# A change to a kernel

A Trainium2 kernel in raw Bass. Each change is traced through the code before it is run; then its result is given, and at the end why.

## The inputs

From the reference program:

~~~python
D_MODEL = 1024
BATCH = 1
SEQ = 512
DEPTH = 2
CONF_WIDTH = 512
CONF_KERNEL = 31
SC_WIDTH = 512
SC_KERNEL = 3
MLA_HEADS = 8
QK_NOPE = 64
QK_ROPE = 32
V_HEAD = 64
Q_LORA = 384
KV_LORA = 256
MLA_WIDTH = MLA_HEADS * V_HEAD
ROPE_THETA = 10000.0
Q_BLOCK = 128
N_BRANCH = 3
LN_EPS = 1e-5
RMS_EPS = 1e-6
DEEPNORM_ALPHA = (2 * DEPTH) ** 0.25
DEEPNORM_BETA = (8 * DEPTH) ** -0.25
ADA_SCALE = 0.5
IN_SIZES = (2 * CONF_WIDTH, CONF_WIDTH, 3 * SC_WIDTH, SC_WIDTH, Q_LORA, KV_LORA, QK_ROPE, MLA_WIDTH, N_BRANCH * D_MODEL)
D_IN = 2 * CONF_WIDTH + CONF_WIDTH + 3 * SC_WIDTH + SC_WIDTH + Q_LORA + KV_LORA + QK_ROPE + MLA_WIDTH + N_BRANCH * D_MODEL
CTX_LEN = 256
GRID_W = 64
N_MIXERS = 2
EXPAND = 2
D_INNER = EXPAND * D_MODEL
MLSTM_HEADS = 4
MLSTM_HEAD_DIM = D_INNER // MLSTM_HEADS
CHUNK = 64
CONV_K = 3
FOURIER_GROUPS = 8
FOURIER_GROUP_DIM = D_INNER // FOURIER_GROUPS
N_MLSTM_LAYERS = (DEPTH + 1) // 2
N_FOURIER_LAYERS = DEPTH // 2
EPS = 1e-6
H = MLSTM_HEADS
def setup_inputs(seed=0):
    out = dict(first_inputs(seed))
    for name, value in second_inputs(seed + 1).items():
        if name != "x":
            out[name + "_2"] = value
    return out
def setup_inputs(seed=0):
    import zlib
    import numpy as np
    out = dict(_drawn_inputs(seed))
    spreads = {}
    factors = {'b_ada': 8.0,
     'conv_a_w': 2.808,
     'conv_a_b': 8.0,
     'ln_a_g': 8.0,
     'ln_a_b': 8.0,
     'q_norm_g': 8.0,
     'kv_norm_g': 8.0,
     'w_uq': 8.0,
     'w_ukv': 4.372,
     'w_c_out': 4.558,
     'm_conv_b_2': 3.446,
     'm_b_i_2': 8.0}
    for name, (base, spread) in spreads.items():
        noise = np.random.default_rng([zlib.crc32(name.encode()), seed]).standard_normal(out[name].shape)
        drawn = base * np.exp(spread * noise) if base else spread * noise
        out[name] = __import__('jax').numpy.asarray(drawn.astype(out[name].dtype))
    for name, factor in factors.items():
        out[name] = (out[name] * factor).astype(out[name].dtype)
    return out
~~~

## The kernel

This version passes the check below. Parts that the changes do not touch are left out, as marked.

~~~python
from contextlib import ExitStack
import numpy as np
import concourse.bass as bass
from concourse import mybir
F32 = mybir.dt.float32
F32R = mybir.dt.float32r
I32 = mybir.dt.int32
ACT = mybir.ActivationFunctionType
ALU = mybir.AluOpType
AX = mybir.AxisListType.X
D = 1024
KT = D // 128
S = 512
L1 = 2
# ... lines 15 to 17 left out
HEADS, NOPE, ROPE, VH = 8, 64, 32, 64
# ... lines 19 to 22 left out
SM_SCALE = (NOPE + ROPE) ** -0.5
CTX = 256
SEQ = CTX + S
GW = 64
GR = S // GW
E2 = 2 * D
MH = 4
DH = E2 // MH
NC = DH // 128
FG = 8
FD = E2 // FG
HP = S // 2 + 2
EPS = 1e-6
BLK = 1024
RING = 3
U_TMP = (0, 1, 3)
ADA_PARTS = 3 * D // S
PER_LAYER = 87
PER_HEAD_A, PER_HEAD_B = 9, 12
BASE_A = L1 * PER_LAYER
BASE_B = BASE_A + MH * PER_HEAD_A
BASE_F = BASE_B + MH * PER_HEAD_B
NBLOCKS = BASE_F + 32 + 16
# ... lines 46 to 66 left out
        self.n, self.at, self.known = 0, {}, known
# ... lines 68 to 73 left out
    def also(self, *label):
        assert label not in self.at, label
        self.at[label] = self.n
    def when(self, *label):
        return self.known[label] if self.known is not None else 1
def program(nc, io, known):
    ctx = ExitStack()
    with ctx:
        base = (nc.sbuf_base + 63) // 64 * 64
        names = [0]
        def at(offset, shape, dtype=F32):
            names[0] += 1
            return nc.alloc_sbuf_tensor_at(f"t{names[0]}_{offset}", list(shape), dtype, offset=base + offset)
        def sem(name):
            return ctx.enter_context(nc.semaphore(name))
        KB = 1024
        R_H, R_U, R_W = 0, 16 * KB, 48 * KB
        R_ADA, R_L, R_B = 84 * KB, 92 * KB, 122 * KB
        R_T, R_Q, R_V, R_C = 138 * KB, 148 * KB, 180 * KB, 196 * KB
        T = 2 * KB
        x = at(R_H, [128, KT, S])
        uH, uL = at(R_U, [128, KT, S], F32R), at(R_U + 16 * KB, [128, KT, S], F32R)
        w_raw = [at(R_W + 4 * KB * i, [128, BLK]) for i in range(RING)]
        w_hi = [at(R_W + 4 * KB * (RING + i), [128, BLK], F32R) for i in range(RING)]
        w_lo = [at(R_W + 4 * KB * (2 * RING + i), [128, BLK], F32R) for i in range(RING)]
# ... lines 99 to 109 left out
        tmp = [at(R_T + T * i, [128, S]) for i in range(5)]
# ... lines 111 to 119 left out
        ident, mask, ones = (at(R_C + T + 512 * i, [128, 128]) for i in range(3))
# ... lines 121 to 126 left out
        ada = at(o_small + 384, [128, 5, 3 * KT])
        o_small += 384 + 480 + 32
        eps_ln, eps_rms = at(o_small, [128, 1]), at(o_small + 32, [128, 1])
        scale1 = at(o_small + 64, [128, 2, KT])
# ... lines 131 to 135 left out
        banks = [ctx.enter_context(nc.psum_tensor(f"bank{i}", [128, 512], F32)) for i in range(8)]
        x_park = nc.dram_tensor("x_park", [KT, 128, S], F32, kind="Internal").ap()
        pe_done, act_done, dve_done = sem("pe_done"), sem("act_done"), sem("dve_done")
        weights_hi, weights_lo = sem("weights_hi"), sem("weights_lo")
        raw_landed = [sem(f"raw_landed{i}") for i in range(RING)]
        ada_landed = [sem(f"ada_landed{i}") for i in range(2)]
        ada_first_landed = [sem(f"ada_first_landed{i}") for i in range(ADA_PARTS)]
        ada_sums, ada_taken, gate_taken = sem("ada_sums"), sem("ada_taken"), sem("gate_taken")
        consts_landed, pos_landed, x_landed = sem("consts_landed"), sem("pos_landed"), sem("x_landed")
        x_parked, x_back, out_stored = sem("x_parked"), sem("x_back"), sem("out_stored")
# ... lines 146 to 151 stand in the diff
        xm_f = [at((166 + 3 * i) * KB, [128, SEQ]) for i in range(2)]
        xmH, xmL = at(172 * KB, [128, SEQ], F32R), at(175 * KB, [128, SEQ], F32R)
        grid_pad = at(178 * KB, [128, GR + 2, GW + 2])
        line_pad = at(178 * KB + 2688, [128, CTX + 2])
        c_acc = [at((182 + 3 * i) * KB, [128, SEQ]) for i in range(2)]
        gate_w = at(188 * KB, [128, 3 * NC, 128], F32R)
# ... lines 158 to 189 left out
        f_rstd = at(F0 + 16 * KB + 1056, [128, S])
        f_s = [at(F0 + 20 * KB + 1056 + 2 * KB * i, [128, S]) for i in range(2)]
        assert F0 + 24 * KB + 1056 <= R_C + T
        xm_park = nc.dram_tensor("xm_park", [MH, NC, 128, SEQ], F32, kind="Internal").ap()
        xc_park = nc.dram_tensor("xc_park", [MH, NC, 128, S], F32, kind="Internal").ap()
# ... lines 195 to 201 stand in the diff
            A_ORDER += [("x", h + 1, 0)] if h + 1 < MH else []
            A_ORDER += [("q", h, 0), ("q", h, 1), ("k", h, 0), ("k", h, 1)]
            A_ORDER += [("gates", h + 1)] + [("x", h + 1, c) for c in (1, 2, 3)] if h + 1 < MH else []
        AB = {key: BASE_A + i for i, key in enumerate(A_ORDER)}
        def B_Z(h): return BASE_B + PER_HEAD_B * h
        def B_W(h): return BASE_B + PER_HEAD_B * h + 8
# ... lines 208 to 210 left out
        F_BANK = (2, 3, 7)
        V_BANK = (6, 7, 2, 3, 6, 7)
        W_BANK = (0, 1, 6, 7)
        GQ, GK, GV = 0, NC, 2 * NC
        cp, ca, cd = (Count(known and known[i]) for i in range(3))
        p, a, d = cp.mark, ca.mark, cd.mark
        P, A, Dn = cp.when, ca.when, cd.when
        def V(name, l=0, j=0, n=1):
            return vec[:, VEC[name, l] + j:VEC[name, l] + j + n]
        block = ctx.enter_context(nc.Block())
# ... lines 221 to 238 left out
        def _(sp):
# ... lines 240 to 259 left out
            for l in range(L1):
                groups = ADA_PARTS // 2 - (l == L1 - 1)
                with sp.Fori(0, groups) as i:
                    load_two_groups(i, l)
                if l == L1 - 1:
                    load_two_groups(groups, l, ahead=0)
                last = PER_LAYER if l == 0 else NBLOCKS - PER_LAYER - RING
                with sp.Fori(24, last // RING) as i:
                    for r in range(RING):
# ... lines 269 to 279 stand in the diff
            def split_to(n):
                while split[0] < min(n, NBLOCKS):
                    b = split[0]
                    act.wait_ge(raw_landed[b % RING], 16 * (b // RING + 1))
                    if b >= RING:
                        act.wait_ge(pe_done, P("block", b - RING))
                    act.activation(w_hi[b % RING][:], w_raw[b % RING][:], ACT.Copy).then_inc(weights_hi, 1)
                    split[0] += 1
            act.dma_start(tmp[0][:].bitcast(I32), io["positions"].partition_broadcast(128)).then_inc(pos_landed, 16)
# ... lines 289 to 301 left out
            def layer_out(l, j):
                act.wait_ge(dve_done, Dn(l, "x_norm", j))
                act.activation(x[:, j, :], x[:, j, :], ACT.Identity, bias=V("ln_b", l, j), scale=V("ln_g", l, j))\
                    .then_inc(act_done, a(l, "y", j))
            def u_high(l, j):
                act.wait_ge(dve_done, Dn(l, "u", j))
# ... lines 308 to 313 stand in the diff
                        layer_out(l - 1, j)
                        if j:
# ... lines 316 to 489 left out
                for j in range(KT):
# ... lines 491 to 495 left out
                    act.activation(tmp[j % 2][:], banks[j % 2][:], ACT.Copy, scale=ada[:, l, 2 * KT + j:2 * KT + j + 1])\
                        .then_inc(act_done, a(l, "wo", j))
                    split_to(B_O(l) + j + 1 + RING)
                    if j == 0:
                        act.wait_ge(pe_done, P(l, "yb", KT - 1, 2))
                        if l:
                            act.wait_ge(x_parked, 16 * KT)
# ... lines 503 to 508 stand in the diff
                        act.wait_ge(pe_done, P(l, "x_sq", j - 2))
# ... lines 510 to 539 stand in the diff
                b = xm_f[c % 2]
                act.wait_ge(pe_done, P("xm", h, c))
                if h and c == 1:
# ... lines 543 to 549 stand in the diff
                act.wait_ge(act_done, A("xm", h, c))
                act.dma_start(xm_park[h, c], b[:]).then_inc(xm_parked[c % 2], 16)
                split_to(AB["x", h, c] + 1 + RING)
                if n:
# ... lines 554 to 559 stand in the diff
                act.activation(c_sig[:], c_acc[c % 2][:], ACT.Tanh).then_inc(act_done, a("c_tanh", h, c))
                act.wait_ge(dve_done, Dn("xc", h, c))
                act.dma_start(xc_park[h, c], c_acc[c % 2][:, CTX:]).then_inc(xc_parked[c % 2], 16)
                if h:
                    act.wait_ge(pe_done, P("k", h - 1, NC - 1))
                act.activation(xcH[:, c, :], c_acc[c % 2][:], ACT.Copy).then_inc(act_done, a("xcH", h, c))
            xm_evac(0, 0)
            act.wait_ge(dve_done, Dn("gate_w", 0))
# ... lines 568 to 572 left out
            for h in range(MH):
# ... lines 574 to 584 left out
                for e in range(NC):
                    act.wait_ge(pe_done, P("k", h, e))
                    act.activation(kH[:, e, CTX:], banks[e % 2][:], ACT.Copy, scale=DH ** -0.5).then_inc(act_done, a("kH", h, e))
                    act.activation(kH[:, e, 0:CTX], banks[2 + e % 2][:, 0:CTX], ACT.Copy, scale=DH ** -0.5).then_inc(act_done, a("kcH", h, e))
                    if e % 2:
                        split_to(AB["k", h, e // 2] + 1 + RING)
                for i in range(4):
                    act.wait_ge(pe_done, P("scores", h, i))
                    if i:
# ... lines 594 to 600 stand in the diff
                    act.wait_ge(act_done, A("s", h, i))
                    act.dma_start(s_park[h, i], xm_f[1][:]).then_inc(s_parked, 16)
                if h + 1 < MH:
                    xc_evac(h + 1, 0)
                    act.wait_ge(pe_done, P("block", AB["gates", h + 1]))
                    split_to(AB["gates", h + 1] + 1 + RING)
# ... lines 607 to 633 left out
            for h in range(MH):
# ... lines 635 to 706 left out
                if h + 1 < MH:
                    load_xm(h + 1)
                for j in range(KT):
# ... lines 710 to 717 stand in the diff
            act.activation(dft1H[:].rearrange("p k c -> p (k c)"), d_raw[:, 0:512], ACT.Copy).then_inc(act_done, a())
            act.activation(dft2H[:].rearrange("p k c -> p (k c)"), d_raw[:, 512:], ACT.Copy).then_inc(act_done, a("dftH"))
            def fu_evac(g):
                for c in range(2):
# ... lines 722 to 724 left out
                    act.activation(f_uH[:, c, :], banks[c][:], ACT.Copy).then_inc(act_done, a("f_uH", g, c))
# ... lines 726 to 732 left out
            def fz_evac(g):
# ... lines 734 to 743 left out
                for c in range(2):
                    act.wait_ge(dve_done, Dn("fy", g, c))
                    act.activation(fyH[:, 2 * g + c, :], f_s[c][:], ACT.Copy, scale=0.5).then_inc(act_done, a("fyH", g, c))
# ... lines 747 to 752 left out
                if g + 1 < FG:
                    fy_evac(g + 1)
# ... lines 755 to 761 stand in the diff
            act.wait_ge(out_stored, 16 * KT)
        @block.vector
        def _(dve):
            def wd(*label):
                dve.wait_ge(dve_done, Dn(*label) if label else cd.n)
            def wa(*label):
                dve.wait_ge(act_done, A(*label))
            def wp(*label):
                dve.wait_ge(pe_done, P(*label))
            def low(dst, src, hi, *label):
                dve.tensor_tensor(dst, src, hi.bitcast(F32), ALU.subtract).then_inc(dve_done, d(*label))
# ... lines 773 to 829 left out
            def products(block):
                l, at = divmod(block, PER_LAYER)
                while made[0] < 16 * ADA_PARTS * (l + 1):
# ... lines 833 to 843 left out
                    else:
                        dve.wait_ge(ada_sums, made[0] - (l and 1))
                        dve.scalar_tensor_tensor(acc[:], src[:], c, acc[:], ALU.mult, ALU.add).then_inc(ada_sums, 1)
                    made[0] += 1
            wd()
            for part in range(4):
                first_ada_part(part)
# ... lines 851 to 856 stand in the diff
                if l == 0:
                    dve.wait_ge(x_landed, 16 * KT)
                wd()
                dve.tensor_scalar(scale1[:, 0, :], ada[:, l, KT:2 * KT], 1.0, None, ALU.add).then_inc(dve_done, d())
# ... lines 861 to 1067 left out
                for j in range(KT):
# ... lines 1069 to 1074 left out
                    for jj in (j - 1, j):
# ... lines 1076 to 1084 left out
                        dve.tensor_tensor(sig[c][:], sig[c][:], sig[c + 2][:], ALU.add).then_inc(dve_done, d(l, "m", jj))
# ... lines 1086 to 1088 left out
                for which, (bias, _, row) in enumerate(ADA_PAIR[l]):
                    ada_out(row, bias, 0, 3 * KT, 3 * KT * which)
                cd.also("ada_out", l)
                dve.wait_ge(x_back, 16 * KT * (l + 1))
                for j in range(KT):
# ... lines 1094 to 1099 stand in the diff
                        .then_inc(dve_done, d(l, "x_cent", j))
                wa(l, "x_std")
# ... lines 1102 to 1147 stand in the diff
                acc = c_acc[c % 2]
                grid = acc[:, CTX:].rearrange("p (r w) -> p r w", w=GW)
# ... lines 1150 to 1158 stand in the diff
                    if out is line and k == 3 or out is grid and k == 0:
                        dve.tensor_scalar(out, src, w(k), bias, ALU.mult, ALU.add).then_inc(dve_done, d())
                    else:
                        wd()
                        dve.scalar_tensor_tensor(out, src, w(k), out, ALU.mult, ALU.add).then_inc(dve_done, d())
                cd.also("conv", h, c)
# ... lines 1165 to 1172 stand in the diff
                if h:
                    wp("gate_k", h - 1, NC - 1)
                wd()
                for n, src in enumerate((w_hi[b % RING], w_lo[b % RING])):
                    v = src[:, 0:12 * 16].bitcast(F32).rearrange("p (t g) -> p t g", g=16)
                    for k in range(2):
                        o = 64 * n + 32 * k
                        dve.tensor_copy(gate_w[:, :, o:o + 8], v[:, :, 8 * k:8 * k + 8]).then_inc(dve_done, d())
# ... lines 1181 to 1285 left out
            for h in range(MH):
# ... lines 1287 to 1358 left out
                for j in range(KT):
                    wp("out", h, j)
# ... lines 1361 to 1368 stand in the diff
            def fu_parts(g):
                for c in range(2):
                    wa("f_uH", g, c)
                    low(f_uL[:, c, :], banks[c][:], f_uH[:, c, :], "f_uL", g, c)
# ... lines 1373 to 1415 left out
        def _(pe):
            def product(out, wh, wl, xh, xl, start, stop):
                pe.matmul(out, wh, xh, start=start, stop=False)
                pe.matmul(out, wh, xl, start=False, stop=False)
                return pe.matmul(out, wl, xh, start=False, stop=stop)
            def w_at(b, s):
                h, lo = w_hi[b % RING], w_lo[b % RING]
                return h[:, s * 128:(s + 1) * 128], lo[:, s * 128:(s + 1) * 128]
            def chunk(out, tiles, label, ends=()):
                for n, (b, s, xh, xl) in enumerate(tiles):
# ... lines 1426 to 1428 left out
                    mm = product(out, wh, wl, xh, xl, n == 0, n == len(tiles) - 1)
# ... lines 1430 to 1433 left out
                    cp.also("block", tiles[-1][0])
# ... lines 1435 to 1438 left out
            def first_chunks(out, b, labels, ready):
                for k in range(KT):
                    pe.wait_ge(dve_done, ready(k))
                    for n, bank in enumerate(out):
# ... lines 1443 to 1445 left out
                        mm = product(bank[:], wh, wl, uH[:, k, :], uL[:, k, :], k == 0, k == KT - 1)
# ... lines 1447 to 1449 left out
            def ada_columns(part, sums, taken):
                for which, acc in enumerate(sums):
                    for j in range(4):
                        o = 24 * which + 4 * part + j
                        mm = pe.matmul(banks[7][:, o:o + 1], acc[:, 128 * j:128 * (j + 1)], ones[:, 0:1], start=True, stop=True)
# ... lines 1455 to 1459 left out
            def pair_columns(b):
                l, n = divmod(b, PER_LAYER)
                if l < L1 and n % 12 == 3 and 12 < n < 12 * ADA_PARTS + 12:
# ... lines 1463 to 1465 left out
                        pe.wait_ge(dve_done, Dn("ada_out", 0) if l else Dn("first_gate"))
# ... lines 1467 to 1472 stand in the diff
            for l in range(L1):
                first_chunks([banks[0], banks[1], banks[4]], B_QL(l), [(l, "q_lat", j) for j in range(3)],
                             lambda k: Dn(l, "uL", k))
# ... lines 1476 to 1493 left out
                for h in range(HEADS):
# ... lines 1495 to 1500 left out
                    tiles = [(B_UQ(l) + (3 * h + k) // 8, (3 * h + k) % 8, qnH[:, k, :], qnL[:, k, :]) for k in range(3)]
# ... lines 1502 to 1636 left out
                for q in range(4):
# ... lines 1638 to 1641 left out
                    for c in range(2):
                        jj = 2 * q + c
                        for k in range(3):
# ... lines 1645 to 1651 left out
                            if n >= 5:
                                pe.wait_ge(dve_done, Dn(l, "gy", *divmod(n - 5, 3)))
# ... lines 1654 to 1657 left out
                pe.wait_ge(dve_done, Dn(l, "mL", KT - 1))
                for j in range(KT):
# ... lines 1660 to 1665 stand in the diff
                    pe.wait_ge(dve_done, Dn(l, "r", j))
                    sum_rows(banks[2], x[:, j, :], KT, j, (l, "x_mean_", j))
                cp.also(l, "x_mean")
# ... lines 1669 to 1682 stand in the diff
                pe.wait_ge(weights_lo, b + 1)
                for n, s in enumerate(slots):
                    wh, wl = w_at(b, s)
                    first, last = n == 0, n == len(slots) - 1
                    product(banks[bank][:], wh, wl, *lat(n), first, last)
                    mm = product(banks[2 + bank][:, 0:CTX], wh, wl, *con(n), first, last)
                mm.then_inc(pe_done, p(*label))
                if end:
                    cp.also("block", b)
            def gate(kt, lat, con, label, free):
# ... lines 1693 to 1696 left out
                for n in range(2):
                    pe.matmul(banks[7][:], w, lat[n], start=(first and n == 0), stop=(last and n == 1))
                    mm = pe.matmul(banks[6][:, 0:CTX], w, con[n], start=(first and n == 0), stop=(last and n == 1))
# ... lines 1700 to 1702 left out
            xs = [0]
            def xm(h, c):
                n = xs[0]
                free = []
                if n >= 2:
                    free = [(act_done, A("xm", *divmod(n - 2, NC)))]
                if h and c < 2:
                    free = [(dve_done, Dn("kL", h - 1, 2 + c, 1)) if c else (act_done, A("xm", h - 1, 2))]
                if h and c == 2:
                    free = [(dve_done, Dn("kL", h - 1, 2, 1)), (dve_done, Dn("kL", h - 1, 3, 1))]
                if h and c == 2:
                    free.append((act_done, A("xm", h, 0)))
                b = AB["x", h, c]
                pair(b, range(KT), lambda k: (uH[:, k, :], uL[:, k, :]), lambda k: (cH2[:, k, :], cL2[:, k, :]),
                     c % 2, ("xm", h, c), free, True)
                xs[0] += 1
            def gate_x(h, c):
                free = [(dve_done, Dn("xmL", h, c))]
                if c == 0:
                    free.append((dve_done, Dn("gate_w", h)))
                gate(GV + c, (xmH[:, CTX:], xmL[:, CTX:]), (xmH[:, 0:CTX], xmL[:, 0:CTX]), ("gate_x", h, c), free)
                if c == 0:
                    cp.also("block", AB["gates", h])
            def gate_q(h, e):
                gate(GQ + e, (qH[:, e, :], qL[:, e, :]), (qcH[:], qcL[:]), ("gate_q", h, e), [(dve_done, Dn("qcL", h, e))])
            def gate_k(h, e):
                gate(GK + e, (kH[:, e, CTX:], kL[:, e, CTX:]), (kH[:, e, 0:CTX], kL[:, e, 0:CTX]), ("gate_k", h, e),
                     [(dve_done, Dn("kL", h, e, 1))])
            def projected(name, h, e, free):
# ... lines 1732 to 1755 stand in the diff
                        gate_q(h, NC - 1)
                    else:
                        gate_k(h, e - 1)
                gate_k(h, NC - 1)
                for i in range(4):
                    if h or i:
                        pe.wait_ge(act_done, A("s", *divmod(4 * h + i - 1, 4)))
                    for k in range(NC):
                        qh, ql = qH[:, k, 128 * i:128 * (i + 1)], qL[:, k, 128 * i:128 * (i + 1)]
                        product(banks[4][:], qh, ql, kH[:, k, CTX:], kL[:, k, CTX:], k == 0, k == NC - 1)
                        mm = product(banks[5][:, 0:CTX], qh, ql, kH[:, k, 0:CTX], kL[:, k, 0:CTX], k == 0, k == NC - 1)
# ... lines 1767 to 1786 left out
            for i in range(4):
                for k, rows in enumerate(g_M + g_m):
                    o = 32 * i + 8 * k
                    mm = pe.transpose(banks[4][:, o:o + 8], rows[0:8, CTX + 128 * i:CTX + 128 * (i + 1)], ident[0:8, 0:8])
            mm.then_inc(pe_done, p("cols"))
            for h in range(MH):
# ... lines 1793 to 1853 left out
                for c in range(NC):
                    pe.wait_ge(dve_done, Dn("yL", h, c))
                    for j in range(4):
# ... lines 1857 to 1862 left out
                        mm = product(banks[W_BANK[j]][:], wh, wl, yH[:, c, :], yL[:, c, :], c == 0, c == NC - 1)
                        if c == NC - 1:
                            mm.then_inc(pe_done, p("out", h, j))
                            if j % 2:
                                cp.also("block", b)
                for j in range(4, KT):
                    pe.wait_ge(dve_done, Dn("x2", h, j - 4))
# ... lines 1870 to 1876 stand in the diff
                    u_chunk(banks[c], B_FU(g) + c, ("fu", g, c))
            def st1(g):
                pe.wait_ge(dve_done, Dn("f_uL", g, 1))
                for t in range(4):
                    if g or t >= 3:
                        pe.wait_ge(dve_done, Dn("f_yYL", g, 0) if t == 3 else Dn("f_yYL", g - 1, 3 if t == 0 else t))
                    for k in range(2):
                        mm = product(banks[F_BANK[t % 3]][:, 0:256], f_uH[:, k, 128 * t:128 * (t + 1)], f_uL[:, k, 128 * t:128 * (t + 1)],
                                     dft1H[:, k, :], dft1L[:, k, :], k == 0, k == 1)
                    mm.then_inc(pe_done, p("st1", g, t))
            def st2(g):
# ... lines 1888 to 1890 left out
                for bank, part, table in ((4, 0, 0), (5, 1, 4), (6, 1, 0)):
                    for t in range(4):
                        mm = product(banks[bank][:, 0:HP], f_yH[:, t, 128 * part:128 * (part + 1)], f_yL[:, t, 128 * part:128 * (part + 1)],
# ... lines 1894 to 1912 left out
            for j in range(KT):
                if j >= 2:
# ... lines 1915 to 1921 stand in the diff
def tiles_of(w):
    k, n = w.shape
    return w.reshape(k // 128, 128, n // 128, 128).transpose(2, 0, 1, 3)
def block_of(tiles):
    b = np.zeros((128, BLK), np.float32)
    for i, t in enumerate(tiles):
# ... lines 1928 to 1994 left out
    xm, o, z = (tiles_of(w[:, i * E2:(i + 1) * E2]) for i in range(3))
# ... lines 1996 to 2050 left out
    ada = [w.reshape(KT, 128, ADA_PARTS, S).transpose(2, 0, 1, 3) for w in (*g["w_ada"], *g["w_ada_2"])]
    ada = np.concatenate([a.reshape(-1, 128, S) for a in (ada[0], np.stack([ada[1], ada[3]], axis=1), ada[2])])
# ... lines 2053 to 2071 left out
        io = {n: nc.dram_tensor(n, a.shape, mybir.dt.from_np(a.dtype), kind="ExternalInput").ap() for n, a in arrays.items()}
# ... lines 2073 to 2078 left out
~~~

## The check

Each version is built for the chip and then run in the instruction-level simulator with its race detector on. The run must end, and the outputs must be finite and agree with the reference within bounds. A version can fail by a data race, a semaphore race, a deadlock, NaN or inf, wrong values, a read of memory that it has not written, or a refusal by the build. The simulator fills memory that was never written with NaN and refuses most reads of bytes that still belong to an earlier tile.

## Change 1, to the kernel above

~~~diff
--- before.py
+++ after.py
@@ -146,6 +146,7 @@
         cH2, cL2 = at(84 * KB, [128, KT, CTX], F32R), at(92 * KB, [128, KT, CTX], F32R)
         xcH, xcL = at(100 * KB, [128, NC, SEQ], F32R), at(112 * KB, [128, NC, SEQ], F32R)
         ctx_x = at(100 * KB, [128, KT, CTX])
+        ctx_tmp = [at((108 + i) * KB, [128, CTX]) for i in range(5)]
         kH, kL = at(124 * KB, [128, NC, SEQ], F32R), at(136 * KB, [128, NC, SEQ], F32R)
         qH, qL = at(148 * KB, [128, NC, S], F32R), at(156 * KB, [128, NC, S], F32R)
         qcH, qcL = at(164 * KB, [128, CTX], F32R), at(165 * KB, [128, CTX], F32R)
@@ -195,7 +196,7 @@
         s_park = nc.dram_tensor("s_park", [MH, 4, 128, SEQ], F32, kind="Internal").ap()
         ctx_landed, dft_landed, mask_landed = sem("ctx_landed"), sem("dft_landed"), sem("mask_landed")
         xm_parked, xc_parked = ([sem(f"{n}_parked{i}") for i in range(2)] for n in ("xm", "xc"))
-        s_parked = sem("s_parked")
+        s_parked, xc_low = sem("s_parked"), sem("xc_low")
         xm_back, xc_back, s_back = sem("xm_back"), sem("xc_back"), sem("s_back")
         A_ORDER = [("x", 0, 0), ("gates", 0), ("x", 0, 1), ("x", 0, 2), ("x", 0, 3)]
         for h in range(MH):
@@ -269,11 +270,24 @@
                         load_block(i * RING + (PER_LAYER * l + r), r)
         @block.gpsimd
         def _(pool):
-            with pool.Fori(0, NBLOCKS // RING) as i:
+            def low_part(b, slot):
+                pool.wait_ge(weights_hi, b + 1)
+                pool.tensor_tensor(w_lo[slot][:], w_raw[slot][:], w_hi[slot][:].bitcast(F32),
+                                   ALU.subtract).then_inc(weights_lo, 1)
+            with pool.Fori(0, BASE_A // RING) as i:
                 for r in range(RING):
-                    pool.wait_ge(weights_hi, i * RING + (r + 1))
-                    pool.tensor_tensor(w_lo[r][:], w_raw[r][:], w_hi[r][:].bitcast(F32),
-                                       ALU.subtract).then_inc(weights_lo, 1)
+                    low_part(i * RING + r, r)
+            for b in range(BASE_A, BASE_B):
+                low_part(b, b % RING)
+                for h in range(MH):
+                    for c in range(NC):
+                        if b == (AB["x", h, 1] + 1 if h and c == 0 else AB["x", h, c] + 3):
+                            pool.wait_ge(act_done, A("xcH", h, c))
+                            pool.tensor_tensor(xcL[:, c, :], c_acc[c % 2][:], xcH[:, c, :].bitcast(F32), ALU.subtract)\
+                                .then_inc(xc_low, 1)
+            with pool.Fori(BASE_B // RING, NBLOCKS // RING) as i:
+                for r in range(RING):
+                    low_part(i * RING + r, r)
         @block.scalar
         def _(act):
             split = [0]
@@ -308,6 +322,20 @@
                 if l and j == 0:
                     act.wait_ge(pe_done, P("block", B_Y(l - 1) + 35))
                 act.activation(uH[:, j, :], tmp[U_TMP[j % 3]][:], ACT.Copy).then_inc(act_done, a(l, "uH", j))
+            def norm_squares(tiles, js, cols, label, tmp=tmp, ready=None):
+                for j in js:
+                    if ready:
+                        act.wait_ge(*ready(j))
+                    if j >= 2:
+                        act.wait_ge(pe_done, P(*label, "sq", j - 2))
+                    act.activation(tmp[j % 2][:, 0:cols], tiles[:, j, :], ACT.Square).then_inc(act_done, a(*label, "sq", j))
+            def norm_std(cols, n, label, tmp=tmp, bank=3):
+                act.wait_ge(pe_done, P(*label, "sq", n - 1))
+                act.activation(tmp[2][:, 0:cols], banks[bank][:, 0:cols], ACT.Sqrt, bias=eps_rms[:], scale=1.0 / (128 * n))\
+                    .then_inc(act_done, a(*label, "std"))
+            def norm_high(hi, j, cols, shift, label, tmp=tmp):
+                act.wait_ge(dve_done, Dn(*label, "scaled", j))
+                act.activation(hi[:, j, :], tmp[3 + j % 2][:, 0:cols], ACT.Identity, bias=shift).then_inc(act_done, a(*label, "uH", j))
             for l in range(L1):
                 for j in range(KT):
                     if l:
@@ -503,6 +531,20 @@
                         for i in range(KT):
                             src = io["x"][i] if l == 0 else x_park[i]
                             act.dma_start(x_old[:, i, :], src).then_inc(x_back, 16)
+                    if l < L1 - 1:
+                        continue
+                    if j == 0:
+                        act.wait_ge(dve_done, Dn(l, "gy", KT - 1, 2))
+                        for i in range(KT):
+                            act.dma_start(ctx_x[:, i, :], io["ctx"][i]).then_inc(ctx_landed, 16)
+                    if j == 1:
+                        act.wait_ge(ctx_landed, 16 * KT)
+                    if 1 <= j <= 3:
+                        norm_squares(ctx_x, range(3 * j - 3, min(3 * j, KT)), CTX, ("nc",), ctx_tmp)
+                    if j == 4:
+                        norm_std(CTX, KT, ("nc",), ctx_tmp, 4)
+                    for i in {5: range(3), 6: range(3, KT)}.get(j, ()):
+                        norm_high(cH2, i, CTX, ada[:, 3, i:i + 1], ("nc",), ctx_tmp)
                 for j in range(KT):
                     act.wait_ge(dve_done, Dn(l, "x_cent", j))
                     if j >= 2:
@@ -510,30 +552,12 @@
                     act.activation(tmp[j % 2][:], x[:, j, :], ACT.Square).then_inc(act_done, a(l, "x_sq", j))
                 act.wait_ge(pe_done, P(l, "x_sq", KT - 1))
                 act.activation(tmp[2][:], banks[3][:], ACT.Sqrt, bias=eps_ln[:], scale=1.0 / D).then_inc(act_done, a(l, "x_std"))
-            def norm_squares(tiles, n, cols, label, ready=None, tmp=tmp):
-                for j in range(n):
-                    if ready:
-                        act.wait_ge(dve_done, Dn(*ready, j))
-                    if j >= 2:
-                        act.wait_ge(pe_done, P(*label, "sq", j - 2))
-                    act.activation(tmp[j % 2][:, 0:cols], tiles[:, j, :], ACT.Square).then_inc(act_done, a(*label, "sq", j))
-                act.wait_ge(pe_done, P(*label, "sq", n - 1))
-                act.activation(tmp[2][:, 0:cols], banks[3][:, 0:cols], ACT.Sqrt, bias=eps_rms[:], scale=1.0 / (128 * n))\
-                    .then_inc(act_done, a(*label, "std"))
-            def norm_high(hi, cols, shift, label):
-                for j in range(KT):
-                    act.wait_ge(dve_done, Dn(*label, "scaled", j))
-                    act.activation(hi[:, j, :], tmp[3 + j % 2][:, 0:cols], ACT.Identity, bias=shift(j)).then_inc(act_done, a(*label, "uH", j))
             for j in range(KT):
                 layer_out(L1 - 1, j)
-                act.dma_start(ctx_x[:, j, :], io["ctx"][j]).then_inc(ctx_landed, 16)
-            act.wait_ge(act_done, A(L1 - 1, "y", KT - 1))
-            norm_squares(x, KT, S, ("n0",))
-            norm_high(uH, S, lambda j: ada[:, 2, j:j + 1], ("n0",))
-            act.wait_ge(ctx_landed, 16 * KT)
-            act.wait_ge(dve_done, Dn("n0", "uL", KT - 1))
-            norm_squares(ctx_x, KT, CTX, ("nc",))
-            norm_high(cH2, CTX, lambda j: ada[:, 3, j:j + 1], ("nc",))
+            norm_squares(x, range(KT), S, ("n0",), ready=lambda j: (act_done, A(L1 - 1, "y", j)))
+            norm_std(S, KT, ("n0",))
+            for j in range(KT):
+                norm_high(uH, j, S, ada[:, 2, j:j + 1], ("n0",))
             xms = [0]
             def xm_evac(h, c):
                 n = xms[0]
@@ -543,7 +567,6 @@
                     act.wait_ge(s_parked, 64 * h)
                 if n >= 2:
                     act.wait_ge(xm_parked[c % 2], 16 * (n // 2))
-                    act.wait_ge(dve_done, Dn("pads", *divmod(n - 2, NC)))
                     act.wait_ge(dve_done, Dn("xmL", *divmod(n - 2, NC)))
                 act.activation(b[:, CTX:], banks[c % 2][:], ACT.Copy).then_inc(act_done, a("xm_l", h, c))
                 act.activation(b[:, 0:CTX], banks[2 + c % 2][:, 0:CTX], ACT.Copy).then_inc(act_done, a("xm", h, c))
@@ -554,6 +577,10 @@
                     act.wait_ge(pe_done, P("gate_x", *divmod(n - 1, NC)))
                     act.wait_ge(dve_done, Dn("xmL", *divmod(n - 1, NC)))
                 act.activation(xmH[:], b[:], ACT.Copy).then_inc(act_done, a("xmH", h, c))
+                act.wait_ge(dve_done, Dn("conv", *divmod(n - 1, NC)) if n else Dn("frames"))
+                act.activation(grid_pad[:, 1:GR + 1, 1:GW + 1], b[:, CTX:].rearrange("p (r w) -> p r w", w=GW), ACT.Copy)\
+                    .then_inc(act_done, a())
+                act.activation(line_pad[:, 1:CTX + 1], b[:, 0:CTX], ACT.Copy).then_inc(act_done, a("pads", h, c))
                 xms[0] += 1
             def xc_evac(h, c):
                 act.wait_ge(dve_done, Dn("conv", h, c))
@@ -594,7 +621,6 @@
                         act.wait_ge(s_parked, 16 * (4 * h + i))
                     else:
                         act.wait_ge(xm_parked[1], 32 * (h + 1))
-                        act.wait_ge(dve_done, Dn("pads", h, NC - 1))
                         act.wait_ge(dve_done, Dn("xmL", h, NC - 1))
                     act.activation(xm_f[1][:, CTX:], banks[4][:], ACT.Copy).then_inc(act_done, a("s_l", h, i))
                     act.activation(xm_f[1][:, 0:CTX], banks[5][:, 0:CTX], ACT.Copy).then_inc(act_done, a("s", h, i))
@@ -710,8 +736,10 @@
                     act.wait_ge(pe_done, P("out", h, j))
                     if j % 2:
                         split_to(B_W(h) + j // 2 + 1 + RING)
-            norm_squares(x, KT, S, ("n1",), ("x2", MH - 1))
-            norm_high(uH, S, lambda j: ada[:, 4, j:j + 1], ("n1",))
+            norm_squares(x, range(KT), S, ("n1",), ready=lambda j: (dve_done, Dn("x2", MH - 1, j)))
+            norm_std(S, KT, ("n1",))
+            for j in range(KT):
+                norm_high(uH, j, S, ada[:, 4, j:j + 1], ("n1",))
             act.wait_ge(dve_done, Dn("n1", "uL", KT - 1))
             act.dma_start(d_raw[:], io["dft"]).then_inc(dft_landed, 16)
             act.wait_ge(dft_landed, 16)
@@ -755,7 +783,8 @@
             for j in range(KT):
                 act.wait_ge(pe_done, P("f_out", j))
                 split_to(B_FO + 2 * j + 2 + RING)
-            norm_squares(x, KT, S, ("nf",), ("x3",), (f_s[0], f_s[1], f_rstd))
+            norm_squares(x, range(KT), S, ("nf",), (f_s[0], f_s[1], f_rstd), ready=lambda j: (dve_done, Dn("x3", j)))
+            norm_std(S, KT, ("nf",), (f_s[0], f_s[1], f_rstd))
             for j in range(KT):
                 act.wait_ge(dve_done, Dn("out", j))
                 act.dma_start(io["out"][j], x[:, j, :]).then_inc(out_stored, 16)
@@ -851,6 +880,28 @@
             dve.wait_ge(ada_taken, 4)
             ada_out(0, 0, 0, 2 * KT)
             cd.also("first_out")
+            def norm_scales(row, g):
+                wd()
+                dve.tensor_scalar(scale1[:, 0, :], ada[:, row, KT:2 * KT], 1.0, None, ALU.add).then_inc(dve_done, d())
+                wd()
+                dve.tensor_tensor(scale1[:, 1, :], scale1[:, 0, :], V("norm_g", 0, KT * g, KT), ALU.mult).then_inc(dve_done, d())
+            def norm_recip(cols, label, tmp=tmp):
+                wa(*label, "std")
+                dve.reciprocal(tmp[2][:, 0:cols], tmp[2][:, 0:cols]).then_inc(dve_done, d())
+                wd()
+            def norm_parts(tiles, hi, lo, js, cols, shift, label, tmp=tmp):
+                def low_part(j):
+                    wa(*label, "uH", j)
+                    dve.scalar_tensor_tensor(lo[:, j, :], tmp[3 + j % 2][:, 0:cols], shift(j), hi[:, j, :].bitcast(F32),
+                                             ALU.add, ALU.subtract).then_inc(dve_done, d(*label, "uL", j))
+                for j in js:
+                    if j >= 2:
+                        wd(*label, "uL", j - 2)
+                    dve.scalar_tensor_tensor(tmp[3 + j % 2][:, 0:cols], tiles[:, j, :], scale1[:, 1, j:j + 1], tmp[2][:, 0:cols],
+                                             ALU.mult, ALU.mult).then_inc(dve_done, d(*label, "scaled", j))
+                    if j > js[0]:
+                        low_part(j - 1)
+                low_part(js[-1])
             def x_norm(l, j):
                 dve.tensor_tensor(x[:, j, :], x[:, j, :], tmp[2][:], ALU.mult).then_inc(dve_done, d(l, "x_norm", j))
             for l in range(L1):
@@ -1094,6 +1145,12 @@
                     wa(l, "wo", j)
                     dve.scalar_tensor_tensor(x[:, j, :], x_old[:, j, :], ALPHA, tmp[j % 2][:], ALU.mult, ALU.add)\
                         .then_inc(dve_done, d(l, "r", j))
+                    if l == L1 - 1 and j == 5:
+                        norm_scales(3, 0)
+                        norm_recip(CTX, ("nc",), ctx_tmp)
+                        norm_parts(ctx_x, cH2, cL2, range(3), CTX, lambda i: ada[:, 3, i:i + 1], ("nc",), ctx_tmp)
+                    if l == L1 - 1 and j == 6:
+                        norm_parts(ctx_x, cH2, cL2, range(3, KT), CTX, lambda i: ada[:, 3, i:i + 1], ("nc",), ctx_tmp)
                 wp(l, "x_mean")
                 for j in range(KT):
                     dve.scalar_tensor_tensor(x[:, j, :], banks[2][:], -1.0 / D, x[:, j, :], ALU.mult, ALU.add)\
@@ -1102,46 +1159,18 @@
                 dve.reciprocal(tmp[2][:], tmp[2][:]).then_inc(dve_done, d())
                 wd()
                 wd()
-            def norm_scales(row, g, label):
-                dve.tensor_scalar(scale1[:, 0, :], ada[:, row, KT:2 * KT], 1.0, None, ALU.add).then_inc(dve_done, d())
-                wd()
-                dve.tensor_tensor(scale1[:, 1, :], scale1[:, 0, :], V("norm_g", 0, KT * g, KT), ALU.mult).then_inc(dve_done, d())
-            def norm_parts(tiles, hi, lo, cols, shift, label):
-                wa(*label, "std")
-                dve.reciprocal(tmp[2][:, 0:cols], tmp[2][:, 0:cols]).then_inc(dve_done, d())
-                wd()
-                for j in range(KT):
-                    t = tmp[3 + j % 2][:, 0:cols]
-                    if j >= 2:
-                        wd(*label, "uL", j - 2)
-                    dve.scalar_tensor_tensor(t, tiles[:, j, :], scale1[:, 1, j:j + 1], tmp[2][:, 0:cols], ALU.mult, ALU.mult)\
-                        .then_inc(dve_done, d(*label, "scaled", j))
-                    if j:
-                        norm_low(j - 1, hi, lo, cols, shift, label)
-                norm_low(KT - 1, hi, lo, cols, shift, label)
-            def norm_low(j, hi, lo, cols, shift, label):
-                wa(*label, "uH", j)
-                dve.scalar_tensor_tensor(lo[:, j, :], tmp[3 + j % 2][:, 0:cols], shift(j), hi[:, j, :].bitcast(F32),
-                                         ALU.add, ALU.subtract).then_inc(dve_done, d(*label, "uL", j))
             for j in range(KT):
                 x_norm(L1 - 1, j)
-            norm_scales(2, 0, "n0")
-            norm_parts(x, uH, uL, S, lambda j: ada[:, 2, j:j + 1], ("n0",))
-            wd()
-            norm_scales(3, 0, "nc")
-            norm_parts(ctx_x, cH2, cL2, CTX, lambda j: ada[:, 3, j:j + 1], ("nc",))
+            norm_scales(2, 0)
+            norm_recip(S, ("n0",))
+            norm_parts(x, uH, uL, range(KT), S, lambda j: ada[:, 2, j:j + 1], ("n0",))
             wd()
             dve.memset(grid_pad[:], 0.0).then_inc(dve_done, d())
             dve.memset(line_pad[:], 0.0).then_inc(dve_done, d())
-            dve.memset(gate_w[:].bitcast(F32), 0.0).then_inc(dve_done, d())
+            dve.memset(gate_w[:].bitcast(F32), 0.0).then_inc(dve_done, d("frames"))
             def xm_parts(h, c):
                 wa("xmH", h, c)
                 low(xmL[:], xm_f[c % 2][:], xmH[:], "xmL", h, c)
-                if h or c:
-                    wd("conv", *divmod(NC * h + c - 1, NC))
-                dve.tensor_copy(grid_pad[:, 1:GR + 1, 1:GW + 1], xm_f[c % 2][:, CTX:].rearrange("p (r w) -> p r w", w=GW))\
-                    .then_inc(dve_done, d())
-                dve.tensor_copy(line_pad[:, 1:CTX + 1], xm_f[c % 2][:, 0:CTX]).then_inc(dve_done, d("pads", h, c))
             def conv(h, c):
                 w = lambda k: V("m_conv_w", 0, 9 * (NC * h + c) + k)
                 bias = V("m_conv_b", 0, NC * h + c)
@@ -1150,9 +1179,9 @@
                 line = acc[:, 0:CTX]
                 n = NC * h + c
                 if n >= 2:
-                    wa("xcH", *divmod(n - 2, NC))
+                    dve.wait_ge(xc_low, n - 1)
                     dve.wait_ge(xc_parked[c % 2], 16 * (n // 2))
-                wd()
+                wa("pads", h, c)
                 steps = [(grid, grid_pad[:, ky:ky + GR, kx:kx + GW], 3 * ky + kx) for ky in range(3) for kx in range(3)]
                 line_steps = [(line, line_pad[:, kx:kx + CTX], 3 + kx) for kx in range(3)]
                 for n, (out, src, k) in enumerate(line_steps[:1] + steps[:3] + line_steps[1:2] + steps[3:6] + line_steps[2:] + steps[6:]):
@@ -1165,8 +1194,6 @@
             def xc_parts(h, c):
                 wa("c_tanh", h, c)
                 twice_sigmoid_times(c_acc[c % 2][:], c_sig[:], c_acc[c % 2][:], "xc", h, c)
-                wa("xcH", h, c)
-                low(xcL[:, c, :], c_acc[c % 2][:], xcH[:, c, :], "xcL", h, c)
             def spread_gates(h):
                 b = AB["gates", h]
                 dve.wait_ge(weights_lo, b + 1)
@@ -1361,8 +1388,9 @@
                     dve.scalar_tensor_tensor(x[:, j, :], banks[W_BANK[j % 4]][:], ada[:, 2, 2 * KT + j:2 * KT + j + 1], x[:, j, :],
                                              ALU.mult, ALU.add).then_inc(dve_done, d("x2", h, j))
                 wd()
-            norm_scales(4, 1, "n1")
-            norm_parts(x, uH, uL, S, lambda j: ada[:, 4, j:j + 1], ("n1",))
+            norm_scales(4, 1)
+            norm_recip(S, ("n1",))
+            norm_parts(x, uH, uL, range(KT), S, lambda j: ada[:, 4, j:j + 1], ("n1",))
             wa("dftH")
             low(dft1L[:].rearrange("p k c -> p (k c)"), d_raw[:, 0:512], dft1H[:].rearrange("p k c -> p (k c)"))
             low(dft2L[:].rearrange("p k c -> p (k c)"), d_raw[:, 512:], dft2H[:].rearrange("p k c -> p (k c)"), "dftL")
@@ -1467,6 +1495,11 @@
                     ada_columns(g % ADA_PARTS, ada_acc[g % 2], ada_taken)
             def sum_rows(bank, tile, n, j, label):
                 pe.matmul(bank[:], ones[:], tile, start=(j == 0), stop=(j == n - 1)).then_inc(pe_done, p(*label))
+            def norm_sums(js, cols, label, tmp=tmp, bank=3):
+                for j in js:
+                    pe.wait_ge(act_done, A(*label, "sq", j))
+                    pe.matmul(banks[bank][:, 0:cols], ones[:], tmp[j % 2][:, 0:cols], start=(j == 0), stop=(j == KT - 1))\
+                        .then_inc(pe_done, p(*label, "sq", j))
             for part in range(4):
                 pe.wait_ge(dve_done, Dn("ada_first", part))
                 ada_columns(part, ada_acc[part % 2][:1], ada_taken)
@@ -1660,6 +1693,8 @@
                     if j >= 2:
                         pe.wait_ge(act_done, A(l, "wo", j - 2))
                     chunk(banks[j % 2][:], [(B_O(l) + j, k, mH[:, k, :], mL[:, k, :]) for k in range(KT)], (l, "wo", j), (B_O(l) + j,))
+                    if l == L1 - 1 and 2 <= j <= 4:
+                        norm_sums(range(3 * j - 6, min(3 * j - 3, KT)), CTX, ("nc",), ctx_tmp, 4)
                 for j in range(KT):
                     if j == 0:
                         pe.wait_ge(dve_done, Dn(l, "gy", KT - 1, 2))
@@ -1669,14 +1704,7 @@
                 for j in range(KT):
                     pe.wait_ge(act_done, A(l, "x_sq", j))
                     sum_rows(banks[3], tmp[j % 2][:], KT, j, (l, "x_sq", j))
-            def norm_sums(n, cols, label, tmp=tmp):
-                for j in range(n):
-                    pe.wait_ge(act_done, A(*label, "sq", j))
-                    pe.matmul(banks[3][:, 0:cols], ones[:], tmp[j % 2][:, 0:cols], start=(j == 0), stop=(j == n - 1))\
-                        .then_inc(pe_done, p(*label, "sq", j))
-            norm_sums(KT, S, ("n0",))
-            norm_sums(KT, CTX, ("nc",))
-            pe.wait_ge(dve_done, Dn("nc", "uL", KT - 1))
+            norm_sums(range(KT), S, ("n0",))
             def pair(b, slots, lat, con, bank, label, free, end):
                 for f in free:
                     pe.wait_ge(*f)
@@ -1732,24 +1760,46 @@
                 xcl = lambda k: (xcH[:, k, CTX:], xcL[:, k, CTX:])
                 xcc = lambda k: (xcH[:, k, 0:CTX], xcL[:, k, 0:CTX])
                 pair(AB[name, h, e // 2], [4 * (e % 2) + k for k in range(NC)], xcl, xcc, e % 2, (name, h, e), free, e % 2 == 1)
-            xm(0, 0)
-            for c in (1, 2, 3):
+            for k in range(KT):
+                pe.wait_ge(dve_done, Dn("n0", "uL", k))
+                for c in range(2):
+                    if k == 0:
+                        pe.wait_ge(weights_lo, AB["x", 0, c] + 1)
+                    product(banks[c][:], *w_at(AB["x", 0, c], k), uH[:, k, :], uL[:, k, :], k == 0, k == KT - 1)
+            pe.wait_ge(dve_done, Dn("nc", "uL", KT - 1))
+            for c in range(2):
+                for k in range(KT):
+                    mm = product(banks[2 + c][:, 0:CTX], *w_at(AB["x", 0, c], k), cH2[:, k, :], cL2[:, k, :], k == 0, k == KT - 1)
+                mm.then_inc(pe_done, p("xm", 0, c))
+                cp.also("block", AB["x", 0, c])
+                xs[0] += 1
+            gate_x(0, 0)
+            for c in (2, 3):
                 xm(0, c)
                 gate_x(0, c - 1)
             for h in range(MH):
                 if h + 1 < MH:
                     xm(h + 1, 0)
                 gate_x(h, NC - 1)
-                for e in range(NC):
-                    if e >= 2:
-                        free = [(dve_done, Dn("qcL", h, e - 2))]
-                    elif e == 0:
-                        free = [(dve_done, Dn("xcL", h, NC - 1)), (act_done, A("xm", h + 1, 0) if h + 1 < MH else A("xm", h, 2))]
-                    else:
-                        free = [(act_done, A("xm", h, 3))]
-                    projected("q", h, e, free)
-                    if e:
-                        gate_q(h, e - 1)
+                b = AB["q", h, 0]
+                pe.wait_ge(act_done, A("xm", h + 1, 0) if h + 1 < MH else A("xm", h, 2))
+                for k in range(NC):
+                    pe.wait_ge(xc_low, NC * h + k + 1)
+                    for e in range(2):
+                        if k == e == 0:
+                            pe.wait_ge(weights_lo, b + 1)
+                        if k == 0 and e:
+                            pe.wait_ge(act_done, A("xm", h, 3))
+                        w = w_at(b, 4 * e + k)
+                        product(banks[e][:], *w, xcH[:, k, CTX:], xcL[:, k, CTX:], k == 0, k == NC - 1)
+                        mm = product(banks[2 + e][:, 0:CTX], *w, xcH[:, k, 0:CTX], xcL[:, k, 0:CTX], k == 0, k == NC - 1)
+                        if k == NC - 1:
+                            mm.then_inc(pe_done, p("q", h, e))
+                cp.also("block", b)
+                gate_q(h, 0)
+                for e in (2, 3):
+                    projected("q", h, e, [(dve_done, Dn("qcL", h, e - 2))])
+                    gate_q(h, e - 1)
                 for e in range(NC):
                     projected("k", h, e, [(dve_done, Dn("kL", h, e - 2, 1) if e >= 2 else Dn("qcL", h, 2 + e))])
                     if e == 0:
@@ -1870,7 +1920,7 @@
                     b = B_W(h) + j // 2
                     chunk(banks[W_BANK[j % 4]][:], [(b, 4 * (j % 2) + c, yH[:, c, :], yL[:, c, :]) for c in range(NC)], ("out", h, j),
                           (b,) if j % 2 else ())
-            norm_sums(KT, S, ("n1",))
+            norm_sums(range(KT), S, ("n1",))
             def fu(g):
                 for c in range(2):
                     pe.wait_ge(dve_done, Dn("fz", g - 2, c) if g >= 2 else Dn("f_uL", 0, c))
@@ -1915,7 +1965,7 @@
                     pe.wait_ge(dve_done, Dn("x3", j - 2))
                 b = B_FO + 2 * j
                 chunk(banks[j % 2][:], [(b + k // 8, k % 8, fyH[:, k, :], fyL[:, k, :]) for k in range(16)], ("f_out", j), (b, b + 1))
-            norm_sums(KT, S, ("nf",), f_s)
+            norm_sums(range(KT), S, ("nf",), f_s)
     return cp.at, ca.at, cd.at
 def columns(v):
     return np.ascontiguousarray(np.asarray(v).reshape(-1, 128).T)
~~~

### Trace

1. Hunks in order.
 - `ctx_tmp`: five [128, 256] F32 tiles at 108–113 KB, beside `ctx_x` (100–108) and under `xcH` (100–112) and `xcL` (112–124).
 - `xc_low`: new semaphore.
 - Pool: the loop over blocks splits into two `Fori` and a Python middle; Pool writes `xcL`.
 - ACT helpers: `norm_squares`, `norm_std` and `norm_high` move up; the context norm ("nc") moves into the last layer's `wo` loop with bank 4.
 - ACT `xm_evac`: gains the pad copies; two `Dn("pads", ...)` waits go.
 - "n1" and "nf" calls reshaped.
 - DVE: norm helpers move; "nc" runs at `wo` j = 5 and 6; the memsets get label "frames"; pad copies and `xcL` leave; `conv` waits on `xc_low` and `pads`.
 - PE: `norm_sums` at `wo` j = 2..4; x(0,0) and x(0,1) interleave over k; q(h,0) and q(h,1) interleave over k.

2. Pool ranges. BASE_A = 2·87 = 174, BASE_B = 174+36 = 210, NBLOCKS = 210+48+48 = 306. All divide by 3, so `Fori(0, 58)`, blocks 174..209 and `Fori(70, 102)` cover every block once, in order. `low_part` waits `weights_hi` b+1 as before, and 174 % 3 = 0 keeps slots aligned.

3. Pool triggers, offsets from 174. The visible order gives x00=0, gates0=1, x01=2, x02=3, x03=4, x10=5, q00=6, q01=7, k=8,9, gates1=10, x11..x13=11..13, x20=14. The triggers are 3, 5, 6, 7 for h=0, then 12, 14, 15, 16, then 21, 23, 24, 25, then 30, 32, 33, 34. They are distinct and in chunk order, 16 in all, so `xc_low` reaches 4h+c+1 exactly after chunk (h, c).

4. Can Pool, parked on `A("xcH", h, c)`, withhold a low part that xcH needs?
 - Parked after block 3: xcH(0,0) lies behind the conv of chunk 0 and at most evacuation of x01. x01 is block 2, whose low part is done.
 - `split_to(AB["x", 0, 1] + 1 + RING)` makes blocks 4 and 5. These need PE blocks 1 and 2, done by gate_x(0,0) and xm(0,1).
 - Parked after 5: xcH(0,1) may follow x02 = block 3, done. Block 6 is split there, so `low_part(6)` is served.
 - Parked after 6: x03 = block 4, done. Parked after 7: x10 = block 5, done.

5. Middle trip, h=1. Block 12 is split in the k loop (`split_to(AB["k", 0, 1] + 1 + RING)` = 13), before `xc_evac(h + 1, 0)`. Pool then waits xcH(1,0), which needs k(0,3), block 9. After block 14 it waits xcH(1,1), needing x11 = block 11. After 16, x13 = block 13. Last trip: after 34 it waits xcH(3,3); x33 is block 31, long done, and block 34 is split with x33 (31+4 = 35). No cycle appears.

6. The `wo` loop with "nc". ACT at j=1 issues sq 0, 1, and sq 2, which waits `P("nc", "sq", 0)`. PE gives that after chunk wo 2, needing only act wo 0 and block B_O+2, already split before the loop. At j=2 sq 5 waits sq 3 on PE, after chunk wo 3 (act wo 1). At j=3 sq 7 waits sq 5, given in PE's j=3 group. At j=4 `norm_std` waits sq 7, given after chunk wo 4, which needs act wo 2. All are ahead of the waiter.

7. DVE at j=5: r 5 needs wo 5, after std in ACT order. It then runs scaled 0, scaled 1, low 0, and so on; ACT after wo 5 runs `norm_high` 0..2. `wd(*label, "uL", j - 2)` protects the two scratch tiles, and at the second call j=3 waits uL 1, j=4 waits uL 2. ACT's wo 6 and wo 7 need older r values only. DVE's r 6, before the second group, needs wo 6, which ACT issues before its j=6 `norm_high`. It closes.

8. Are 100–113 KB free that early? PE's wo 0 follows `Dn(l, "mL", KT - 1)`, and ACT waits `gy` and wo 0 before the DMA, so every earlier reader is finished except of what wo itself reads. The addresses of `mH`, `mL` and `x_old` are among the left-out lines, so overlap cannot be decided here. `cH2` at 84 KB is written after "scaled", which follows `ada_out`. `cd.also("ada_out", l)` precedes the r loop, so `ada[:, 3]` is written too.

9. Bank 4 holds the "nc" sum while `wo` uses banks 0 and 1. Its earlier results were read by DVE before mL, and PE waits for that. Separate banks keep their accumulation bits apart; the Trainium skill says a first matmul clears its own 2 KiB bank only. Bank 2 and bank 3 serve x_mean and x_sq unchanged.

10. First x blocks. Blocks 0 and 2 sit in slots 0 and 2 together, with gates in slot 1. The interleave waits `weights_lo` for each at k=0. Banks 2 and 3 are written after n0 uL 7 and nc uL 7, past the readers of x_mean and the n0 std. `xs[0]` is 2 before xm(0,2), which then waits A xm(0,0). Labels stay complete.

11. q interleave: four banks 0–3, one group each. Bank 0 and 2 wait A xm(h+1,0) (or (h,2) for h=3), bank 1 and 3 wait A xm(h,3). Every k waits `xc_low` 4h+k+1, so `xcH` and `xcL` are both ready. Both q marks precede `cp.also("block", b)`.

12. Pads on ACT. Frames are zeroed by DVE and ACT waits "frames" for n=0. For n>0 it waits conv(n-1), closing the overwrite of pads being read. Could this cycle? The removed code had `wd("conv", n-1)` inside `xm_parts`, so conv(n-1) comes before xm_parts(n) on DVE. It needs pads(n-1) and xc_low n-2 (through chunk n-3), all earlier on ACT.

13. Removed `Dn("pads", n-2)` waits on `xm_f`: is the pad read finished before the buffer is rewritten? xm_evac(n-1) waited conv(n-2), and conv waits `wa("pads", ...)`. For the score write into `xm_f[1]`, xm_evac(h+1,0), or xc_evac(3,3) at the end, waited conv(h,3). Ordered.

14. `conv` lost `wd()` and the wait on xcH. `c_acc` reuse waits `xc_low` n-1, that is chunk n-2; Pool itself waited xcH, so both readers are covered, and `xc_parked` remains for the DMA. For `xcL` overwrite at h≥1, xcH waits k(h-1,3) on PE and Pool waits xcH.

15. Operands: Pool's subtract is SBUF to SBUF; ACT copies with 3-D views are plain; PSUM reads are by ACT. `scale1` is rewritten behind `wd()`, and `norm_recip` ends with `wd()`. "nf" passes its tmp by position and `ready` by name, matching the signature.

16. Weighing: no fault was found on any printed line. The riskiest access is the early use of 100–113 KB, closed only as far as the `gy` wait and the mL order show; the Pool waits on xcH close by the block arithmetic of steps 4 and 5. A pass is forecast.

Verdict before the run: it passes the check (chance of passing: 77 in 100).

### Result

The version passed the check.

## Why change 1 passed

A near version deadlocked:

~~~text
DeadlockException: Deadlock detected!
simulate(): machine quiescent with 60 timeline(s) still parked — deadlock:
  core 0 I-1331: parked on SemWait { wait: SyncWait { sync_type: semaphore, id: 101, ant_name: Some("act_done"), wait_mode: sem_ge_imm, wait_value: Some(517), wait_reg: None }, receive_overhead_ns: 35 }
  core 0 I-16069: parked on SemWait { wait: SyncWait { sync_type: semaphore, id: 104, ant_name: Some("weights_lo"), wait_mode: sem_ge_imm, wait_value: Some(184), wait_reg: None }, receive_overhead_ns: 29 }
[cut]
~~~

From that version to this one:

~~~diff
--- before.py
+++ after.py
@@ -282,5 +282,5 @@
                 for h in range(MH):
                     for c in range(NC):
-                        if b == AB["x", h, c] + 3:
+                        if b == (AB["x", h, 1] + 1 if h and c == 0 else AB["x", h, c] + 3):
                             pool.wait_ge(act_done, A("xcH", h, c))
                             pool.tensor_tensor(xcL[:, c, :], c_acc[c % 2][:], xcH[:, c, :].bitcast(F32), ALU.subtract)\
~~~

The riskiest new thing is Pool doing two jobs in order: low parts of weight blocks, and `xcL`. While it waits on `act_done` for `A("xcH", h, c)`, it serves no later block. For h ≥ 1, ACT issues that xcH only after `act.wait_ge(pe_done, P("k", h - 1, NC - 1))`.

BASE_A is 174. At offsets from it, x(1, 0) is block 5, the two k blocks of head 0 are 8 and 9, the gates block is 10 and x(1, 1) is 11. The last k products of head 0 read block 9, which is 183.

The near version's `b == AB["x", h, c] + 3` gives 5 + 3 = 8, block 182. Pool then waits for xcH(1, 0) with 183 low parts counted. PE needs `weights_lo` at 183 + 1 = 184 for block 183, and Pool alone supplies it. The message shows a wait for `weights_lo` 184 and one for `act_done` 517. The first is likely PE and the second likely Pool, since no engine is named.

`AB["x", h, 1] + 1 if h and c == 0` gives 12, past block 9. ACT splits block 12 by `split_to(AB["k", h, e // 2] + 1 + RING)`, up to 9 + 1 + 3 = 13, before `xc_evac(h + 1, 0)`. Rule, from the code: an in-order engine must not wait on a result that needs its own later output.

The trace in hindsight. The forecast was right. Steps 3 and 5 decided it: they put the head 1 trigger at offset 12 and noted that xcH(1,0) "needs k(0,3), block 9", which is the dependency the near version's run broke. Step 8 left the overlap of 100–113 KB open and step 9 took bank 4's earlier readers from left-out lines; the pass settles both for the simulator, and the chip was not run. Step 4's order of conv and evacuation also rested partly on lines not shown.

To carry over. When work that waits on another engine is inserted into an in-order stream that also feeds the pipeline, find the last item of that stream which the awaited result needs, and check that the wait comes after it, for the first head and for later heads separately.
